# A change to a kernel

A Trainium2 kernel in Tile for eight cores. Each change is traced through the code before it is run; then its result is given, and at the end why.

## The inputs

From the reference program:

~~~python
D_MODEL = 1024
BATCH = 1
SEQ = 1024
DEPTH = 2
GRID_W = 64
CTX_LEN = 256
HEAD_DIM = 64
EPS = 1e-6
NEG_INF = -1e30
A_HEADS = 8
A_KV_HEADS = 2
A_GROUP = A_HEADS // A_KV_HEADS
A_WINDOW = 128
A_BLOCK = 128
A_WIDTH = A_HEADS * HEAD_DIM
A_KV_WIDTH = A_KV_HEADS * HEAD_DIM
ROPE_BASE = 10000.0
B_GROUPS = 4
B_WIDTH = B_GROUPS * HEAD_DIM
CONV_W = 3
R_HEADS = 4
R_WIDTH = R_HEADS * HEAD_DIM
R_CHUNK = 128
F_GROUPS = 4
F_WIDTH = F_GROUPS * HEAD_DIM
N_BRANCH = 4
IN_NAMES = ("a_q", "a_k", "a_v", "a_z", "b_u", "b_b", "b_c", "b_z", "r_q", "r_k", "r_v", "r_z", "f_u", "f_z", "merge")
IN_SIZES = (A_WIDTH, A_KV_WIDTH, A_KV_WIDTH, A_WIDTH, B_WIDTH, B_WIDTH, B_WIDTH, B_WIDTH,
            R_WIDTH, R_WIDTH, R_WIDTH, R_WIDTH, F_WIDTH, F_WIDTH, N_BRANCH * D_MODEL)
IN_WIDTH = sum(IN_SIZES)
CTX_KV_NAMES = ("a_k", "a_v", "r_k", "r_v")
kernel_name = "hybrid_gated_branch_diffusion_trunk"
_drawn_inputs = setup_float32
def setup_float32(seed: int = 0) -> dict:
    key = jax.random.key(0)
    ks = jax.random.split(key, 18)
    f32 = jnp.float32
    def nrm(k, shape, scale):
        return jax.random.normal(k, shape, f32) * scale
    decay_base = jnp.log(2.0 ** (5.0 + jnp.arange(R_HEADS, dtype=f32)) - 1.0)
    return {
        "x": nrm(ks[0], (BATCH, SEQ, D_MODEL), 1.0),
        "c": nrm(ks[1], (BATCH, D_MODEL), 1.0),
        "ctx": nrm(ks[2], (BATCH, CTX_LEN, D_MODEL), 1.0),
        "c_ctx": nrm(ks[3], (D_MODEL,), 1.0),
        "w_ada": nrm(ks[4], (DEPTH, D_MODEL, 3 * D_MODEL), 0.5 * D_MODEL ** -0.5),
        "b_ada": nrm(ks[5], (DEPTH, 3 * D_MODEL), 0.02),
        "norm_pre": 1.0 + nrm(ks[6], (DEPTH, D_MODEL), 0.05),
        "norm_post": 1.0 + nrm(ks[7], (DEPTH, D_MODEL), 0.05),
        "w_in": nrm(ks[8], (DEPTH, D_MODEL, IN_WIDTH), D_MODEL ** -0.5),
        "attn_sink": nrm(ks[9], (DEPTH, A_HEADS), 0.5),
        "conv_w": nrm(ks[10], (DEPTH, CONV_W, B_WIDTH), CONV_W ** -0.5),
        "conv_b": nrm(ks[11], (DEPTH, B_WIDTH), 0.02),
        "ret_decay": decay_base + nrm(ks[12], (DEPTH, 2, R_HEADS), 0.1),
        "w_o_attn": nrm(ks[13], (DEPTH, A_WIDTH, D_MODEL), A_WIDTH ** -0.5),
        "w_o_conv": nrm(ks[14], (DEPTH, B_WIDTH, D_MODEL), B_WIDTH ** -0.5),
        "w_o_ret": nrm(ks[15], (DEPTH, R_WIDTH, D_MODEL), R_WIDTH ** -0.5),
        "w_o_fourier": nrm(ks[16], (DEPTH, F_WIDTH, D_MODEL), F_WIDTH ** -0.5),
        "w_out": nrm(ks[17], (DEPTH, D_MODEL, D_MODEL), D_MODEL ** -0.5),
    }
def setup_float32(seed=0):
    import zlib
    import numpy as np
    out = dict(_drawn_inputs(seed))
    spreads = {}
    factors = {'norm_post': 2.73, 'attn_sink': 8.0, 'conv_b': 8.0}
    for name, (base, spread) in spreads.items():
        noise = np.random.default_rng([zlib.crc32(name.encode()), seed]).standard_normal(out[name].shape)
        drawn = base * np.exp(spread * noise) if base else spread * noise
        out[name] = __import__('jax').numpy.asarray(drawn.astype(out[name].dtype))
    for name, factor in factors.items():
        out[name] = (out[name] * factor).astype(out[name].dtype)
    return out
def setup_inputs():
    return {k: jnp.asarray(v).astype(jnp.bfloat16) for k, v in setup_float32(0).items()}
~~~

## The kernel

This version passes the check below. Parts that the changes do not touch are left out, as marked.

~~~python
import numpy as np
import ml_dtypes
import concourse.bass as bass
import concourse.tile as tile
from concourse import mybir
F32 = mybir.dt.float32
BF16 = mybir.dt.bfloat16
I32 = mybir.dt.int32
AF = mybir.ActivationFunctionType
ALU = mybir.AluOpType
AX = mybir.AxisListType
GROUPS = [list(range(8))]
RING = 8
EPS = 1e-6
BIG_NEG = -1e30
R8 = ("core_a", "core_b", "hbm")
OFF = dict(a_q=0, a_kv=512, a_z=768, b_u=1280, b_b=1536, b_c=1792, b_z=2048,
           r_q=2304, r_k=2560, r_v=2816, r_z=3072, f_u=3328, f_z=3584, merge=3840)
def input_shard_spec():
    return {
        "x": (None, R8, None),
        "ctx": (None, R8, None),
        "w_ada": (None, None, R8),
        "b_ada": (None, R8),
        "w_o_attn": (None, None, R8),
        "w_o_conv": (None, None, R8),
        "w_o_ret": (None, None, R8),
        "w_o_fourier": (None, None, R8),
    }
T1 = dict(mask=(0, 256), cos=(256, 128), sin=(384, 128), dft=(512, 2048), dftc=(2560, 128))
T1W = 2688
T2 = {}
_o = 0
for _n, _w in (("eU", 16), ("mU", 16), ("ekw", 2), ("ekc", 4), ("eD", 256), ("mD", 256),
               ("eDc", 128), ("mDc", 128), ("exi", 256), ("halo", 4)):
    T2[_n] = (_o, _w)
    _o += _w
T2W = _o
def _tables():
    t1 = np.zeros((8, 128, T1W), np.float64)
    t2 = np.zeros((8, 128, T2W), np.float64)
    p = np.arange(128)
    inv = 10000.0 ** (-np.arange(0, 32, 2) / 32.0)
# ... lines 44 to 51 left out
        row, col = n // 64, n % 64
# ... lines 53 to 73 left out
        def put(name, v):
            o, w = T2[name]
            t2[c][:, o:o + w] = np.asarray(v).reshape(-1, w) if np.ndim(v) > 1 else v
        s = np.arange(8)
        eU = np.stack([np.maximum(128 * (c - 1 - s), 0), np.maximum(128 * (s - c - 1), 0)])
        mU = np.stack([(s < c) * 1.0, (s > c) * 1.0])
# ... lines 80 to 84 left out
        mm, cc = p[:, None], p[None, :]
# ... lines 86 to 106 left out
def kernel(tc, ins, outs):
    nc = tc.nc
    t1_np, t2_np, cb_np, cf_np = _tables()
    t1_d = nc.inline_tensor(t1_np, name="tab_core_bf")
    t2_d = nc.inline_tensor(t2_np, name="tab_core_f32")
    cb_d = nc.inline_tensor(cb_np, name="tab_const_bf")
    cf_d = nc.inline_tensor(cf_np, name="tab_const_f32")
    pid = nc.partition_id()
    prev = (pid + 7) % 8
    nxt = (pid + 1) % 8
    colw = (pid + pid // 2 + (pid + 3) // 8 + ((pid + 2) // 8) * 2 + (pid + 1) // 8) * 256
    import contextlib
    with contextlib.ExitStack() as es:
        cpool = es.enter_context(tc.sbuf_pool(name="const", bufs=1))
        apool = es.enter_context(tc.sbuf_pool(name="act", bufs=1))
        wpool = es.enter_context(tc.sbuf_pool(name="wts", bufs=1))
        tpool = es.enter_context(tc.sbuf_pool(name="tmp", bufs=2))
        psum = es.enter_context(tc.psum_pool(name="ps", bufs=1))
        def pj():
            return psum.tile([128, 512], F32, name="pj", bufs=2)
        def ax(dt=F32):
            return psum.tile([128, 512 if dt == F32 else 1024], dt, name="ax" if dt == F32 else "axb", tag="ax", bufs=2)
        def sc():
            return psum.tile([128, 1024], F32, name="sc", bufs=2)
        warm = cpool.tile([128, 4], F32, name="warm")
        nc.vector.memset(warm[:], 1.0)
        nc.scalar.activation(warm[:, 1:2], warm[:, 0:1], AF.Tanh)
        cT = cpool.tile([128, 2, 8], BF16, name="cT")
        nc.sync.dma_start(out=cT[:, 0, :], in_=ins["c"][0, :].rearrange("(p j) -> p j", j=8))
        nc.sync.dma_start(out=cT[:, 1, :], in_=ins["c_ctx"][:].rearrange("(p j) -> p j", j=8))
        def ring(name):
            return wpool.tile([128, 2048], BF16, name=name, tag="ring", bufs=RING)
        def load_ada(l):
            src = ins["w_ada"][l].rearrange("(p j) c -> p j c", j=8)
            r = []
            for hf in range(2):
                t = ring("wada")[:, 0:1536].rearrange("p (j c) -> p j c", j=4)
                nc.sync.dma_start(out=t, in_=src[:, 4 * hf:4 * hf + 4, :])
                r.append(t)
            return r
        wada = [load_ada(0), None]
        xrow = apool.tile([128, 1024], BF16, name="xrow", tag="kwc")
        crow = apool.tile([32, 1024], BF16, name="crow", tag="th")
        cb = cpool.tile([128, 896], BF16, name="cb")
        nc.scalar.dma_start(out=cb[:], in_=cb_d[:, :])
        nc.scalar.dma_start(out=xrow[:], in_=ins["x"][0])
        nc.scalar.dma_start(out=crow[:], in_=ins["ctx"][0])
        def load_bada(l):
            t = tpool.tile([1, 384], BF16, name="bada", tag=("rot", "zth")[l], bufs=1)
            nc.sync.dma_start(out=t[:], in_=ins["b_ada"][l, :].unsqueeze(0))
            return t
        bada = [load_bada(0), None]
        vrow = cpool.tile([48, 128], BF16, name="vrow")
        nc.sync.dma_start(out=vrow[0:16, :], in_=ins["norm_pre"][:, :].rearrange("l (t p) -> (l t) p", p=128))
        nc.sync.dma_start(out=vrow[16:32, :], in_=ins["norm_post"][:, :].rearrange("l (t p) -> (l t) p", p=128))
        nc.sync.dma_start(out=vrow[32:44, :], in_=ins["conv_w"][:, :, :].rearrange("l w (t p) -> (l w t) p", p=128))
        nc.sync.dma_start(out=vrow[44:48, :], in_=ins["conv_b"][:, :].rearrange("l (t p) -> (l t) p", p=128))
        t1 = cpool.tile([128, T1W], BF16, name="t1")
        t2 = cpool.tile([128, T2W], F32, name="t2")
        rdec = cpool.tile([128, 16], BF16, name="rdec")
        cf = cpool.tile([128, 128], F32, name="cf")
        sinkr = cpool.tile([1, 16], BF16, name="sinkr")
        sinkc = cpool.tile([4, 2], BF16, name="sinkc")
        def load_tables1():
            nc.sync.dma_start(out=t1[:, 0:512], in_=t1_d[bass.ds(pid, 1)].squeeze(0)[:, 0:512])
            nc.sync.dma_start(out=rdec[:], in_=ins["ret_decay"][:, :, :].rearrange("l d h -> (l d h)").partition_broadcast(128))
        def load_tables2():
            nc.sync.dma_start(out=t2[:], in_=t2_d[bass.ds(pid, 1)].squeeze(0))
            nc.sync.dma_start(out=cf[:], in_=cf_d[:, 128:256])
        def load_tables3():
            nc.sync.dma_start(out=sinkr[:], in_=ins["attn_sink"][:, :].rearrange("l h -> (l h)").unsqueeze(0))
            for b in range(2):
                nc.sync.dma_start(out=sinkc[2 * b:2 * b + 2, :], in_=ins["attn_sink"][0, :].rearrange("(g u b) -> b u g", u=2, b=2)[b])
            nc.sync.dma_start(out=t1[:, 512:T1W], in_=t1_d[bass.ds(pid, 1)].squeeze(0)[:, 512:T1W])
        ident = cb[:, 0:128]
        cd_t, sd_t = cb[:, 128:256], cb[:, 256:384]
        bones_b = cb[:, 384:512]
# ... lines 184 to 187 left out
        onesrow = cpool.tile([1, 128], BF16, name="onesrow")
        nc.vector.memset(onesrow[:], 1.0)
        def t1s(name):
            o, w = T1[name]
            return t1[:, o:o + w]
        def t2s(name):
            o, w = T2[name]
            return t2[:, o:o + w]
        def wchunk(l, off):
            t = ring("wc")[:].rearrange("p (k c) -> p k c", k=8)
            nc.sync.dma_start(out=t, in_=ins["w_in"][l].rearrange("(k p) c -> p k c", p=128)[:, :, bass.ds(off, 256)])
            return t
        W = [dict() for _ in range(2)]
        def load_weights(l):
            w = W[l]
            for n in ("a_kv", "r_k", "r_v", "f_u"):
                w[n] = wchunk(l, OFF[n])
            if l == 0:
                load_tables1()
            for n in ("b_u", "b_c"):
                w[n] = wchunk(l, OFF[n])
            if l == 0:
                load_tables2()
            w["r_q"] = wchunk(l, OFF["r_q"])
            w["col"] = wchunk(l, colw)
            if l == 0:
                load_tables3()
            wm = [ring("wm")[:].rearrange("p (k i c) -> p k i c", k=8, i=2) for _ in range(2)]
            src = ins["w_in"][l].rearrange("(k p) c -> p k c", p=128)
            for i in range(4):
                nc.sync.dma_start(out=wm[i // 2][:, :, i % 2, :], in_=src[:, :, bass.ds(pid * 128 + (OFF["merge"] + 1024 * i), 128)])
            w["m"] = wm
            if l == 0:
                wada[1] = load_ada(1)
            wo = wpool.tile([128, 10, 128], BF16, name="wo", bufs=1)
            for n, o, m in (("w_o_attn", 0, 4), ("w_o_conv", 4, 2), ("w_o_ret", 6, 2), ("w_o_fourier", 8, 2)):
                nc.sync.dma_start(out=wo[:, o:o + m, :], in_=ins[n][l].rearrange("(t p) c -> p t c", p=128))
            w["o"] = wo
            w["out"] = []
            for j in range(4):
                t = ring("wout")[:].rearrange("p (k c) -> p k c", k=2)
                nc.sync.dma_start(out=t, in_=ins["w_out"][l].rearrange("(k p) c -> p k c", p=128)[:, 2 * j:2 * j + 2, :])
                w["out"].append(t)
        load_weights(0)
        cf32 = cpool.tile([128, 16], F32, name="cf32")
        cth = cpool.tile([128, 16], F32, name="cth")
        csil = cpool.tile([128, 2, 8], BF16, name="csil")
# ... lines 235 to 238 left out
        with tc.issue_after(cth_i.ins):
            nc.scalar.activation(warm[:, 2:3], warm[:, 0:1], AF.Sqrt)
        modc = cpool.tile([128, 2, 24, 2], F32, name="modc")
        modin = cpool.tile([128, 2, 6], F32, name="modin")
        modr = [cpool.tile([128, 8, 6], F32, name=f"modr{l}") for l in range(2)]
        def buffers_a(l):
            n = 160 if l == 0 else 128
            b = dict(hTall=apool.tile([128, 8, 8 * n], BF16, name="hTall", tag="big"),
                     r2=apool.tile([128, 8, 2 * n], BF16, name="r2"),
                     g1ca=apool.tile([128, 8, 264], BF16, name="g1ca"),
                     g1xa=apool.tile([128, 8, 768], BF16, name="g1xa"))
            if l == 0:
                b["mod0"] = modr[0]
            return b
        def buffers_b(l):
            n = 160 if l == 0 else 128
            b = dict(ysB=apool.tile([128, 8, 6 * n], BF16, name="ysB"),
                     ysA=apool.tile([128, 8, 4 * n], BF16, name="ysA", tag="g1xa"),
                     tot0=apool.tile([128, 8, 64], BF16, name="tot0"),
                     tot64=apool.tile([128, 8, 64], BF16, name="tot64"))
            if l == 0:
                b["mod1"] = modr[1]
                b["tot128"] = apool.tile([128, 8, 32], BF16, name="tot128")
            return b
        class Exchange:
            def __init__(self, outs_):
                self.b = outs_
                self.es = contextlib.ExitStack()
                self.cc = self.es.enter_context(tc.collective(replica_groups=GROUPS, shared_outs=[t[:] for t in outs_.values()], sems=len(outs_)))
                self.n = 0
            def send(self, name, src, **kw):
                t = self.b[name]
                sem = self.cc.sems[self.n]
                self.n += 1
                inc = self.cc.remote_dma_broadcast_einops(t[:], src, remote_sem=sem, **(kw or dict(repeat="R p f -> S p R f" if len(src.shape) == 2 else "R p k f -> S p R (k f)")))
                self.cc.wait_inc(sem, inc, acquire=[t[:]])
                return t
            def close(self):
                self.es.close()
        X = Exchange(buffers_a(0))
        def ada(l):
            ps = ax()
            for t in range(3):
                for j in range(8):
                    nc.tensor.matmul(ps[:, 2 * t:2 * t + 2], lhsT=wada[l][j // 4][:, j % 4, t * 128:(t + 1) * 128], rhs=csil[:, :, j],
                                     start=(j == 0), stop=False)
                nc.tensor.matmul(ps[:, 2 * t:2 * t + 2], lhsT=bada[l][:, t * 128:(t + 1) * 128], rhs=onesrow[:, 0:2],
                                 start=False, stop=True)
            nc.vector.tensor_copy(out=modin[:, l], in_=ps[:, 0:6])
            X.send(f"mod{l}", modin[:, l])
        vps = ax(BF16)
        nc.tensor.transpose(vps[:, 0:48], vrow[:], ident[0:48, 0:48])
        vcol = cpool.tile([128, 48], F32, name="vcol")
        nc.vector.tensor_copy(out=vcol[:], in_=vps[:, 0:48])
        ada(0)
        xT = apool.tile([128, 8, 160], F32, name="xT", bufs=1)
        xps = ax(BF16)
        for t in range(8):
            nc.tensor.transpose(xps[:, t * 128:(t + 1) * 128], xrow[:, t * 128:(t + 1) * 128], ident)
        nc.vector.tensor_copy(out=xT[:, :, 0:128], in_=xps[:].rearrange("p (t n) -> p t n", t=8))
        cps = ax(BF16)
        for t in range(8):
            nc.tensor.transpose(cps[:, t * 32:(t + 1) * 32], crow[:, t * 128:(t + 1) * 128], ident[0:32, 0:32])
        nc.vector.tensor_copy(out=xT[:, :, 128:160], in_=cps[:, 0:256].rearrange("p (t n) -> p t n", t=8))
        smod = cpool.tile([128, 2, 8, 2], F32, name="smod")
        gmod = cpool.tile([128, 2, 8, 2], F32, name="gmod")
        def mods(l):
            nc.vector.tensor_copy(out=modc[:, l].rearrange("p g c -> p (g c)"), in_=modr[l][:].rearrange("p r f -> p (r f)"))
            nc.vector.scalar_tensor_tensor(out=smod[:, l], in0=modc[:, l, 8:16, :], scalar=1.0,
                                           in1=vcol[:, l * 8:l * 8 + 8].unsqueeze(2).to_broadcast([128, 8, 2]),
                                           op0=ALU.add, op1=ALU.mult)
            nc.vector.tensor_tensor(out=gmod[:, l], in0=modc[:, l, 16:24, :],
                                    in1=vcol[:, 16 + l * 8:16 + l * 8 + 8].unsqueeze(2).to_broadcast([128, 8, 2]), op=ALU.mult)
        mods(0)
        lgB = cpool.tile([128, 16], F32, name="lgB")
        tA = cpool.tile([128, 16], F32, name="tA")
        tB = cpool.tile([128, 16], F32, name="tB")
        lgP = cpool.tile([128, 2, 2, 2], F32, name="lgP")
        lgBv = lgB[:].rearrange("p (l d h) -> p l d h", l=2, d=2)
        sm = cpool.tile([128, 2, 56], F32, name="sm")
        wU = sm[:, :, 0:32].rearrange("p l (s a d) -> p l s a d", s=8, a=2)
        wkw = sm[:, :, 32:40].rearrange("p l (d h) -> p l d h", d=2)
        wkc = sm[:, :, 40:56].rearrange("p l (d k h) -> p l d k h", d=2, k=2)
        XI = cpool.tile([128, 2, 2, 2, 128], BF16, name="XI")
        DT = cpool.tile([128, 2, 4, 128], BF16, name="DT")
        DTc = cpool.tile([128, 4, 64], BF16, name="DTc")
        def decay_logs():
            nc.vector.tensor_scalar(out=tA[:], in0=rdec[:], scalar1=-1.0, scalar2=None, op0=ALU.mult)
            nc.vector.tensor_tensor(out=tA[:], in0=tA[:], in1=rdec[:], op=ALU.min)
            nc.scalar.activation(tB[:], tA[:], AF.Exp)
            nc.scalar.activation(tB[:], tB[:], AF.Ln, bias=1.0)
            nc.vector.tensor_scalar(out=tA[:], in0=rdec[:], scalar1=0.0, scalar2=None, op0=ALU.min)
            nc.vector.tensor_tensor(out=lgB[:], in0=tA[:], in1=tB[:], op=ALU.subtract)
            lv = lgB[:].rearrange("p (l d a b) -> p l d a b", l=2, d=2, a=2)
            for l in range(2):
                for b in range(2):
                    nc.vector.tensor_copy(out=lgP[b * 64:(b + 1) * 64, l], in_=lv[b * 64:(b + 1) * 64, l, :, :, b])
        def decay_small(l):
            eU = t2s("eU").rearrange("p (d s) -> p d s", d=2)
            mU = t2s("mU").rearrange("p (d s) -> p d s", d=2)
            ekc = t2s("ekc").rearrange("p (d k) -> p d k", d=2)
            for d in range(2):
                nc.vector.tensor_tensor(out=wU[:, l, :, :, d], in0=eU[:, d, :].unsqueeze(2).to_broadcast([128, 8, 2]),
# ... lines 342 to 344 left out
            nc.vector.tensor_tensor(out=wkw[:, l], in0=t2s("ekw").unsqueeze(2).to_broadcast([128, 2, 4]), in1=lgBv[:, l], op=ALU.mult)
# ... lines 346 to 349 left out
        def decay_big(l):
# ... lines 351 to 356 left out
            ed = apool.tile([128, 2, 4, 128], F32, name="ed", tag=("th", "Uw")[l])
# ... lines 358 to 362 left out
            if l == 0:
                edc = apool.tile([128, 2, 4, 64], F32, name="edc", tag="Uw")
# ... lines 365 to 371 left out
        def rstd_from(ps_ap, shape, eps, name):
            v = tpool.tile(shape, F32, name=name + "v", tag="rsv", bufs=1)
            y = tpool.tile(shape, F32, name=name + "y", tag="rsy", bufs=1)
            t = tpool.tile(shape, F32, name=name + "t", tag="rst", bufs=1)
# ... lines 376 to 380 left out
            for _ in range(3):
                nc.vector.tensor_tensor(out=t[:], in0=y[:], in1=y[:], op=ALU.mult)
                nc.vector.scalar_tensor_tensor(out=t[:], in0=t[:], scalar=-0.5, in1=v[:], op0=ALU.mult, op1=ALU.mult)
                nc.vector.scalar_tensor_tensor(out=y[:], in0=t[:], scalar=1.5, in1=y[:], op0=ALU.add, op1=ALU.mult)
            return y
        def rstd_sqrt(ms_ap, n, eps, name):
            y = tpool.tile([128, 160], F32, name=name, tag="rsq", bufs=2)
            nc.scalar.activation(y[:, 0:n], ms_ap, AF.Sqrt, bias=epsc[eps])
            nc.vector.reciprocal(out=y[:, 0:n], in_=y[:, 0:n])
            return y
        epsc = {}
        for ec, ev in enumerate((EPS, 16 * EPS)):
            e_t = cpool.tile([128, 1], F32, name=f"eps{ec}")
            nc.vector.memset(e_t[:], ev)
            epsc[ev] = e_t[:]
        def ms_matmul(sq, n):
            ms = ax()
            for t in range(8):
                nc.tensor.matmul(ms[:, 0:n], lhsT=ones_b, rhs=sq[:, t, 0:n], start=(t == 0), stop=(t == 7))
            return ms[:, 0:n]
        def new_sq():
            return apool.tile([128, 8, 160], BF16, name="sq", tag="ctall", bufs=1)
        SHUF = [(i + 16) % 32 for i in range(32)]
        def rope(dsts, src, T):
            rot = tpool.tile([128, 6, 128], BF16, name="rot", bufs=1)
            m1 = tpool.tile([128, 6, 128], BF16, name="rm1", bufs=1)
            nc.vector.stream_shuffle(out=rot[:, 0:T], in_=src, mask=SHUF)
            nc.vector.tensor_tensor(out=m1[:, 0:T], in0=src, in1=t1s("cos").unsqueeze(1).to_broadcast([128, T, 128]), op=ALU.mult)
            nc.vector.tensor_tensor(out=rot[:, 0:T], in0=rot[:, 0:T], in1=t1s("sin").unsqueeze(1).to_broadcast([128, T, 128]), op=ALU.mult)
            for dst, a, b in dsts:
                nc.vector.tensor_tensor(out=dst, in0=m1[:, a:b], in1=rot[:, a:b], op=ALU.add)
        for l in range(2):
            upd = l == 0
            NR = 160 if upd else 128
            w = W[l]
            if l == 0:
                sq = new_sq()
                for hf in range(2):
                    sl = slice(4 * hf, 4 * hf + 4)
                    nc.scalar.activation(sq[:, sl], xT[:, sl], AF.Square)
            rs = rstd_sqrt(ms_matmul(sq, 160), 160, EPS, "pre")
            hT = apool.tile([128, 8, 160], BF16, name="hT", bufs=1)
            xn = apool.tile([128, 8, 160], F32, name="xn", tag="Uw", bufs=1)
            for hf in range(2):
                sl = slice(4 * hf, 4 * hf + 4)
                nc.vector.tensor_tensor(out=xn[:, sl], in0=xT[:, sl], in1=rs[:].unsqueeze(1).to_broadcast([128, 4, 160]), op=ALU.mult)
            tmpc = tpool.tile([128, 8, 32], F32, name="tmpc", bufs=1)
            nc.vector.tensor_tensor(out=tmpc[:], in0=xn[:, :, 128:160], in1=smod[:, l, :, 1:2].to_broadcast([128, 8, 32]), op=ALU.mult)
            nc.vector.tensor_tensor(out=hT[:, :, 128:160], in0=tmpc[:], in1=modc[:, l, 0:8, 1:2].to_broadcast([128, 8, 32]), op=ALU.add)
            for t in range(8):
                if t % 3 != 2:
                    h_i = nc.scalar.activation(hT[:, t, 0:128], xn[:, t, 0:128], AF.Identity, scale=smod[:, l, t, 0:1], bias=modc[:, l, t, 0:1])
                else:
                    nc.vector.tensor_scalar(out=hT[:, t, 0:128], in0=xn[:, t, 0:128], scalar1=smod[:, l, t, 0:1],
                                            scalar2=modc[:, l, t, 0:1], op0=ALU.mult, op1=ALU.add)
            with tc.issue_after(h_i.ins):
                nc.scalar.activation(warm[:, 1:2], warm[:, 0:1], AF.Exp)
            hTall = X.send("hTall", hT[:, :, 0:NR])
            def proj(wt, n=NR):
                ps = pj()
                for c in range(2):
                    for k in range(8):
                        nc.tensor.matmul(ps[:, c * n:(c + 1) * n], lhsT=wt[:, k, c * 128:(c + 1) * 128], rhs=hT[:, k, 0:n], start=(k == 0), stop=(k == 7))
                return ps[:, 0:2 * n].rearrange("p (c n) -> p c n", c=2)
            NT = 8 if upd else 6
            g1c = apool.tile([128, 264], BF16, name="g1c")
            ctv = g1c[:, 0:256].rearrange("p (y n) -> p y n", y=8)
            kr_in = apool.tile([128, 5, 128], BF16, name="kr_in")
            avr = apool.tile([128, 128], BF16, name="avr")
# ... lines 450 to 457 left out
            rvT = apool.tile([128, 2, 128], BF16, name="rvT")
# ... lines 459 to 461 left out
            fuT = apool.tile([128, 2, 128], BF16, name="fuT")
# ... lines 463 to 466 left out
            bu = apool.tile([128, 2, 160], BF16, name="bu")
            ps = proj(w["b_u"])
            nc.scalar.copy(bu[:, :, 0:NR], ps)
            cu = apool.tile([128, 2, 130], F32, name="cu")
            cuc = apool.tile([128, 2, 34], F32, name="cuc")
# ... lines 472 to 486 left out
            g1x = apool.tile([128, 768], BF16, name="g1x")
            rkT = apool.tile([128, 2, 128], BF16, name="rkT")
# ... lines 489 to 492 left out
            rkr = apool.tile([128, 256], BF16, name="rkr")
            rvr = apool.tile([128, 256], BF16, name="rvr")
# ... lines 495 to 497 left out
            kw = apool.tile([128, 2, 256], BF16, name="kw")
# ... lines 499 to 509 left out
            nc.vector.tensor_copy(out=uv[64:128], in_=upv[64:128, :, 64:128])
            g1xa = X.send("g1xa", g1x[:])
            ps = proj(w["r_q"])
            nc.scalar.copy(kr_in[:, 3:5, :], ps[:, :, 0:128])
            rqc = apool.tile([128, 2, 32], BF16, name="rqc")
            if upd:
                nc.vector.tensor_copy(out=rqc[:], in_=ps[:, :, 128:160])
            q_ro = apool.tile([128, 6, 128], BF16, name="q_ro")
            rope([(q_ro[:, 4:6], 0, 2)], kr_in[:, 3:5], 2)
            hav = hTall[:].rearrange("p s (k n) -> p s k n", k=8)
            p2 = apool.tile([128, 8, 2, NR], BF16, name="p2", tag="Uw")
            chunks = [(0, 64), (64, 64)] + ([(128, 32)] if upd else [])
            for ci, (r0, wd) in enumerate(chunks):
                for c in range(2):
                    ps = pj()
                    for k in range(8):
                        nc.tensor.matmul(ps[:, 0:8 * wd], lhsT=w["col"][:, k, c * 128:(c + 1) * 128], rhs=hav[:, :, k, r0:r0 + wd],
                                         start=(k == 0), stop=(k == 7))
                    pv = ps[:, 0:8 * wd].rearrange("p (s n) -> p s n", s=8)
                    if c == 0:
                        nc.scalar.copy(p2[:, :, c, r0:r0 + wd], pv)
                    else:
                        nc.vector.tensor_copy(out=p2[:, :, c, r0:r0 + wd], in_=pv)
            r2 = X.send("r2", p2[:].rearrange("p s c n -> p s (c n)"), rearrange="R p S f -> S p R f")
            r2v = r2[:].rearrange("p r (c n) -> p (r c) n", c=2)
            rope([(q_ro[:, 0:4], 0, 4)], r2v[:, 0:4, 0:128], 4)
            qc = r2v[:, 0:4, 128:160] if upd else None
            bb = r2v[:, 8:10]
            ys = apool.tile([128, 10, 160], BF16, name="ys")
            zs = apool.tile([128, 10, 160], BF16, name="zs")
            for a, b, o in ((10, 16, 4), (4, 8, 0)):
                n = b - a
                th_ = tpool.tile([128, 6, 160], BF16, name="zth", bufs=1)
# ... lines 543 to 550 left out
            cv = apool.tile([128, 2, 160], F32, name="cv", tag="yr")
# ... lines 552 to 564 left out
            def ctxT(y, kt):
                return ctall[:, y, kt * 128:(kt + 1) * 128]
            ctall = apool.tile([128, 8, 256], BF16, name="ctall")
            nc.vector.tensor_copy(out=ctall[:, 0:NT].rearrange("p y (s n) -> p y s n", s=8),
                                  in_=g1ca[:, :, 0:NT * 32].rearrange("p s (y n) -> p y s n", y=NT))
            kall = apool.tile([128, 640], BF16, name="kall")
            ksw = apool.tile([128, 640], BF16, name="ksw")
            vall = apool.tile([128, 5, 128], BF16, name="vall")
# ... lines 573 to 577 left out
            rkc = apool.tile([128, 2, 256], BF16, name="rkc")
            rvc = apool.tile([128, 2, 256], BF16, name="rvc")
# ... lines 580 to 598 left out
            kwc = apool.tile([128, 2, 2, 256], BF16, name="kwc")
            for d in range(2):
                for kt in range(2):
                    nc.gpsimd.tensor_tensor(out=kwc[:, d, kt].rearrange("p (h e) -> p h e", h=4),
                                            in0=rkc[:, kt].rearrange("p (h e) -> p h e", h=4),
                                            in1=wkc[:, l, d, kt, :].unsqueeze(2).to_broadcast([128, 4, 64]), op=ALU.mult)
            Uw = apool.tile([128, 9, 256], BF16, name="Uw")
            nc.gpsimd.tensor_tensor(out=Uw[:, 0:8].rearrange("p s (a e) -> p s a e", a=4),
                                    in0=g1xa[:, :, 512:768].rearrange("p s (a e) -> p s a e", a=4),
                                    in1=wU[:, l].rearrange("p s a d -> p s (a d)").unsqueeze(3).to_broadcast([128, 8, 4, 64]), op=ALU.mult)
            cp = ax()
            for a in range(2):
                for d in range(2):
# ... lines 612 to 621 left out
            Rt = apool.tile([128, 2, 2, 64], BF16, name="Rt")
            nc.scalar.copy(Rt[:].rearrange("p a d e -> p (a d e)"), rp[:, 0:256])
            qxi = apool.tile([128, 2, 2, 128], BF16, name="qxi")
            for d in range(2):
                nc.vector.tensor_tensor(out=qxi[:, d], in0=q_ro[:, 4:6], in1=XI[:, l, d], op=ALU.mult)
            sT = apool.tile([128, 4, 128], BF16, name="sT")
            sTv = sT[:].rearrange("p (a b) n -> p a b n", a=2)
            DTv = DT[:, l].rearrange("p (a b) n -> p a b n", a=2)
            for b in range(2):
                P = slice(b * 64, (b + 1) * 64)
# ... lines 632 to 635 left out
            if upd:
                sTc = apool.tile([128, 4, 64], BF16, name="sTc")
                sTcv = sTc[:].rearrange("p (a b) n -> p a b n", a=2)
                DTcv = DTc[:].rearrange("p (a b) n -> p a b n", a=2)
                for b in range(2):
                    P = slice(b * 64, (b + 1) * 64)
# ... lines 642 to 649 left out
            for h in range(4):
                a, b = h // 2, h % 2
                P = slice(b * 64, (b + 1) * 64)
# ... lines 653 to 659 left out
            yr = apool.tile([128, 2, 160], F32, name="yr")
# ... lines 661 to 666 left out
            y2 = apool.tile([128, 2, 160], BF16, name="y2")
# ... lines 668 to 681 left out
            PQ = apool.tile([128, 2, 256], BF16, name="PQ")
            nc.scalar.copy(PQ[:], fp[:].rearrange("p (c n) -> p c n", c=2))
            if upd:
                fuc = apool.tile([128, 2, 256], BF16, name="fuc")
# ... lines 686 to 696 left out
                PQc = apool.tile([128, 2, 64], BF16, name="PQc")
# ... lines 698 to 708 left out
            X = Exchange(buffers_b(l))
            ysB = X.send("ysB", ys[:, 4:10, 0:NR])
            def softmax_T(s_ps, n, kts, dst):
                nm = tpool.tile([128, 1], F32, name="nm", bufs=4)
                nc.vector.tensor_reduce(out=nm[:], in_=s_ps, op=ALU.max, axis=AX.X, negate=True)
                p = tpool.tile([128, 641], BF16, name="p", bufs=2)
                ss = tpool.tile([128, 1], F32, name="ss", bufs=4)
                nc.scalar.activation(p[:, 0:n], s_ps, AF.Exp, bias=nm[:], accum_out=ss[:])
                nc.vector.reciprocal(out=ss[:], in_=ss[:])
                pn = tpool.tile([128, 256], BF16, name="pn", bufs=1)
# ... lines 719 to 723 left out
            if upd:
                qcc = apool.tile([128, 4, 32], BF16, name="qcc")
                nc.gpsimd.tensor_copy(out=qcc[:], in_=qc)
                oc = ax()
                for g in range(2):
                    P = slice(g * 64, (g + 1) * 64)
                    s_ps = sc()
                    for b in range(2):
                        B = slice(b * 64, (b + 1) * 64)
# ... lines 733 to 736 left out
                    pTc = tpool.tile([128, 5, 128], BF16, name="pT", bufs=2)
# ... lines 738 to 744 left out
            for t in range(4):
                orw = tpool.tile([128, 128], BF16, name="orw", bufs=2)
                for b in range(2):
                    h = 2 * t + b
                    g = h // 4
                    B = slice(b * 64, (b + 1) * 64)
                    G = slice(g * 64, (g + 1) * 64)
# ... lines 752 to 757 left out
                    nm = tpool.tile([128, 1], F32, name="nm", bufs=4)
                    nc.vector.tensor_reduce(out=nm[:], in_=s_ps[:, 0:641], op=ALU.max, axis=AX.X, negate=True)
                    p = tpool.tile([128, 641], BF16, name="p", bufs=2)
                    ss = tpool.tile([128, 1], F32, name="ss", bufs=4)
# ... lines 762 to 765 left out
                    pT = tpool.tile([128, 5, 128], BF16, name="pT", bufs=2)
# ... lines 767 to 775 left out
                    nc.vector.tensor_scalar(out=orw[:, B], in0=o_ps[:, 0:64], scalar1=ss[:], scalar2=None, op0=ALU.mult)
                ot = ax(BF16)
                nc.tensor.transpose(ot[:, 0:128], orw[:], ident)
                nc.vector.tensor_tensor(out=ys[:, t, 0:128], in0=ot[:, 0:128], in1=zs[:, t, 0:128], op=ALU.mult)
            ysA = X.send("ysA", ys[:, 0:4, 0:NR])
            if l == 0:
                bada[1] = load_bada(1)
                ada(1)
                mods(1)
                with tc.issue_after(h_i.ins):
                    decay_small(1)
            th = apool.tile([128, 4, 1280], BF16, name="th", tag="th")
# ... lines 788 to 803 left out
            totT = apool.tile([128, 8, 160], BF16, name="totT")
            def branch(i, lo, hi, r0, wd, c0, dst):
                n = 8 * wd
                ps = pj()
                for t in range(lo, hi):
                    src = yav[:, :, t, r0:r0 + wd] if t < 4 else ybv[:, :, t - 4, r0:r0 + wd]
                    nc.tensor.matmul(ps[:, 0:n], lhsT=w["o"][:, t, :], rhs=src, start=(t == lo), stop=(t == hi - 1))
                nc.vector.scalar_tensor_tensor(out=dst, in0=th[:, i, c0:c0 + n], scalar=1.0, in1=ps[:, 0:n], op0=ALU.add, op1=ALU.mult)
# ... lines 812 to 817 left out
            for (r0, wd), c0 in zip(chunks, cols):
                n = 8 * wd
                branch(0, 0, 4, r0, wd, c0, th[:, 0, c0:c0 + n])
                tot = tpool.tile([128, 512], BF16, name="tot", bufs=2)
# ... lines 822 to 825 left out
            if upd:
                X = Exchange(buffers_a(1))
            else:
                X = Exchange(dict(oall=apool.tile([128, 8, 1024], BF16, name="oall", tag="big")))
            s_i = nc.scalar.activation(warm[:, 3:4], totT[:, 0, 0:1], AF.Sqrt, scale=0.0, bias=1.0)
            if l == 0:
                load_weights(1)
            sq = new_sq()
            yg = apool.tile([128, 8, 160], F32, name="yg", tag="Uw", bufs=1)
            for t0, tn in ((0, 3), (3, 3), (6, 2)):
# ... lines 836 to 856 left out
            else:
                xo = apool.tile([128, 8, 128], BF16, name="xo", tag="kw")
# ... lines 859 to 865 left out
        orow = apool.tile([128, 1024], BF16, name="orow", tag="kwc")
# ... lines 867 to 875 left out
~~~

## The check

Each version is built for the chip and then run in the instruction-level simulator with its race detector on. The run must end, and the outputs must be finite and agree with the reference within bounds. A version can fail by a data race, a semaphore race, a deadlock, NaN or inf, wrong values, a read of memory that it has not written, or a refusal by the build. The simulator fills memory that was never written with NaN and refuses most reads of bytes that still belong to an earlier tile. Tile gives a tile its slot at its first write; tiles of one tag take their slots in the order in which the code first writes them, while other ready work may be reordered; a deadlock over slots is found when the kernel is built.

## Change 1, to the kernel above

~~~diff
--- before.py
+++ after.py
@@ -31,11 +31,12 @@
 T1W = 2688
 T2 = {}
 _o = 0
-for _n, _w in (("eU", 16), ("mU", 16), ("ekw", 2), ("ekc", 4), ("eD", 256), ("mD", 256),
-               ("eDc", 128), ("mDc", 128), ("exi", 256), ("halo", 4)):
+for _n, _w in (("eU", 16), ("mU", 16), ("ekw", 2), ("ekc", 4), ("halo", 4), ("eD", 256), ("mD", 256),
+               ("eDc", 128), ("mDc", 128), ("exi", 256)):
     T2[_n] = (_o, _w)
     _o += _w
 T2W = _o
+T2S = 42
 def _tables():
     t1 = np.zeros((8, 128, T1W), np.float64)
     t2 = np.zeros((8, 128, T2W), np.float64)
@@ -144,6 +145,8 @@
                 nc.sync.dma_start(out=t, in_=src[:, 4 * hf:4 * hf + 4, :])
                 r.append(t)
             return r
+        rdec = cpool.tile([128, 16], BF16, name="rdec")
+        nc.sync.dma_start(out=rdec[:], in_=ins["ret_decay"][:, :, :].rearrange("l d h -> (l d h)").partition_broadcast(128))
         wada = [load_ada(0), None]
         xrow = apool.tile([128, 1024], BF16, name="xrow", tag="kwc")
         crow = apool.tile([32, 1024], BF16, name="crow", tag="th")
@@ -152,32 +155,35 @@
         nc.scalar.dma_start(out=xrow[:], in_=ins["x"][0])
         nc.scalar.dma_start(out=crow[:], in_=ins["ctx"][0])
         def load_bada(l):
-            t = tpool.tile([1, 384], BF16, name="bada", tag=("rot", "zth")[l], bufs=1)
+            t = tpool.tile([1, 384], BF16, name="bada", tag=("rot", "bada1")[l], bufs=1)
             nc.sync.dma_start(out=t[:], in_=ins["b_ada"][l, :].unsqueeze(0))
             return t
         bada = [load_bada(0), None]
+        def pace(dma, trigger):
+            tc.add_manual_dep(dma.ins, trigger.ins.name, mybir.DependencyInfo(mybir.DependencyClass.Sync, mybir.DependencyReason.DATA),
+                              reason="weights behind the exchange")
         vrow = cpool.tile([48, 128], BF16, name="vrow")
-        nc.sync.dma_start(out=vrow[0:16, :], in_=ins["norm_pre"][:, :].rearrange("l (t p) -> (l t) p", p=128))
+        nc.scalar.dma_start(out=vrow[0:16, :], in_=ins["norm_pre"][:, :].rearrange("l (t p) -> (l t) p", p=128))
         nc.sync.dma_start(out=vrow[16:32, :], in_=ins["norm_post"][:, :].rearrange("l (t p) -> (l t) p", p=128))
         nc.sync.dma_start(out=vrow[32:44, :], in_=ins["conv_w"][:, :, :].rearrange("l w (t p) -> (l w t) p", p=128))
         nc.sync.dma_start(out=vrow[44:48, :], in_=ins["conv_b"][:, :].rearrange("l (t p) -> (l t) p", p=128))
         t1 = cpool.tile([128, T1W], BF16, name="t1")
         t2 = cpool.tile([128, T2W], F32, name="t2")
-        rdec = cpool.tile([128, 16], BF16, name="rdec")
         cf = cpool.tile([128, 128], F32, name="cf")
         sinkr = cpool.tile([1, 16], BF16, name="sinkr")
         sinkc = cpool.tile([4, 2], BF16, name="sinkc")
+        nc.sync.dma_start(out=t2[:, 0:T2S], in_=t2_d[bass.ds(pid, 1)].squeeze(0)[:, 0:T2S])
         def load_tables1():
             nc.sync.dma_start(out=t1[:, 0:512], in_=t1_d[bass.ds(pid, 1)].squeeze(0)[:, 0:512])
-            nc.sync.dma_start(out=rdec[:], in_=ins["ret_decay"][:, :, :].rearrange("l d h -> (l d h)").partition_broadcast(128))
         def load_tables2():
-            nc.sync.dma_start(out=t2[:], in_=t2_d[bass.ds(pid, 1)].squeeze(0))
+            r = nc.sync.dma_start(out=t2[:, T2S:T2W], in_=t2_d[bass.ds(pid, 1)].squeeze(0)[:, T2S:T2W])
             nc.sync.dma_start(out=cf[:], in_=cf_d[:, 128:256])
-        def load_tables3():
             nc.sync.dma_start(out=sinkr[:], in_=ins["attn_sink"][:, :].rearrange("l h -> (l h)").unsqueeze(0))
             for b in range(2):
                 nc.sync.dma_start(out=sinkc[2 * b:2 * b + 2, :], in_=ins["attn_sink"][0, :].rearrange("(g u b) -> b u g", u=2, b=2)[b])
-            nc.sync.dma_start(out=t1[:, 512:T1W], in_=t1_d[bass.ds(pid, 1)].squeeze(0)[:, 512:T1W])
+            return r
+        def load_tables3():
+            return nc.sync.dma_start(out=t1[:, 512:T1W], in_=t1_d[bass.ds(pid, 1)].squeeze(0)[:, 512:T1W])
         ident = cb[:, 0:128]
         cd_t, sd_t = cb[:, 128:256], cb[:, 256:384]
         bones_b = cb[:, 384:512]
@@ -195,30 +201,27 @@
             return t2[:, o:o + w]
         def wchunk(l, off):
             t = ring("wc")[:].rearrange("p (k c) -> p k c", k=8)
-            nc.sync.dma_start(out=t, in_=ins["w_in"][l].rearrange("(k p) c -> p k c", p=128)[:, :, bass.ds(off, 256)])
-            return t
+            d = nc.sync.dma_start(out=t, in_=ins["w_in"][l].rearrange("(k p) c -> p k c", p=128)[:, :, bass.ds(off, 256)])
+            return t, d
         W = [dict() for _ in range(2)]
-        def load_weights(l):
+        P1 = ("a_kv", "r_k", "r_v", "f_u", "b_u", "b_c", "r_q")
+        def load_p1(l, names):
+            first = None
+            for n in names:
+                W[l][n], d = wchunk(l, colw if n == "col" else OFF[n])
+                first = first or d
+            return first
+        def load_wm(l, j):
+            t = ring("wm")[:].rearrange("p (k i c) -> p k i c", k=8, i=2)
+            src = ins["w_in"][l].rearrange("(k p) c -> p k c", p=128)
+            first = None
+            for i in range(2):
+                d = nc.sync.dma_start(out=t[:, :, i, :], in_=src[:, :, bass.ds(pid * 128 + (OFF["merge"] + 1024 * (2 * j + i)), 128)])
+                first = first or d
+            W[l].setdefault("m", []).append(t)
+            return first
+        def load_out(l):
             w = W[l]
-            for n in ("a_kv", "r_k", "r_v", "f_u"):
-                w[n] = wchunk(l, OFF[n])
-            if l == 0:
-                load_tables1()
-            for n in ("b_u", "b_c"):
-                w[n] = wchunk(l, OFF[n])
-            if l == 0:
-                load_tables2()
-            w["r_q"] = wchunk(l, OFF["r_q"])
-            w["col"] = wchunk(l, colw)
-            if l == 0:
-                load_tables3()
-            wm = [ring("wm")[:].rearrange("p (k i c) -> p k i c", k=8, i=2) for _ in range(2)]
-            src = ins["w_in"][l].rearrange("(k p) c -> p k c", p=128)
-            for i in range(4):
-                nc.sync.dma_start(out=wm[i // 2][:, :, i % 2, :], in_=src[:, :, bass.ds(pid * 128 + (OFF["merge"] + 1024 * i), 128)])
-            w["m"] = wm
-            if l == 0:
-                wada[1] = load_ada(1)
             wo = wpool.tile([128, 10, 128], BF16, name="wo", bufs=1)
             for n, o, m in (("w_o_attn", 0, 4), ("w_o_conv", 4, 2), ("w_o_ret", 6, 2), ("w_o_fourier", 8, 2)):
                 nc.sync.dma_start(out=wo[:, o:o + m, :], in_=ins[n][l].rearrange("(t p) c -> p t c", p=128))
@@ -228,7 +231,7 @@
                 t = ring("wout")[:].rearrange("p (k c) -> p k c", k=2)
                 nc.sync.dma_start(out=t, in_=ins["w_out"][l].rearrange("(k p) c -> p k c", p=128)[:, 2 * j:2 * j + 2, :])
                 w["out"].append(t)
-        load_weights(0)
+        load_p1(0, P1[0:2])
         cf32 = cpool.tile([128, 16], F32, name="cf32")
         cth = cpool.tile([128, 16], F32, name="cth")
         csil = cpool.tile([128, 2, 8], BF16, name="csil")
@@ -236,8 +239,19 @@
         nc.vector.tensor_scalar(out=cf32[:], in0=cT[:].rearrange("p a j -> p (a j)"), scalar1=0.5, scalar2=None, op0=ALU.mult)
         nc.vector.scalar_tensor_tensor(out=csil[:].rearrange("p a j -> p (a j)"), in0=cth[:], scalar=1.0, in1=cf32[:],
                                        op0=ALU.add, op1=ALU.mult)
+        lgB = cpool.tile([128, 16], F32, name="lgB")
+        tA = cpool.tile([128, 16], F32, name="tA")
+        tB = cpool.tile([128, 16], F32, name="tB")
+        nc.vector.tensor_scalar(out=tA[:], in0=rdec[:], scalar1=-1.0, scalar2=None, op0=ALU.mult)
+        nc.vector.tensor_tensor(out=tA[:], in0=tA[:], in1=rdec[:], op=ALU.min)
         with tc.issue_after(cth_i.ins):
+            ex_i = nc.scalar.activation(tB[:], tA[:], AF.Exp)
+        with tc.issue_after(ex_i.ins):
+            ln_i = nc.scalar.activation(tB[:], tB[:], AF.Ln, bias=1.0)
+        with tc.issue_after(ln_i.ins):
             nc.scalar.activation(warm[:, 2:3], warm[:, 0:1], AF.Sqrt)
+        nc.vector.tensor_scalar(out=tA[:], in0=rdec[:], scalar1=0.0, scalar2=None, op0=ALU.min)
+        nc.vector.tensor_tensor(out=lgB[:], in0=tA[:], in1=tB[:], op=ALU.subtract)
         modc = cpool.tile([128, 2, 24, 2], F32, name="modc")
         modin = cpool.tile([128, 2, 6], F32, name="modin")
         modr = [cpool.tile([128, 8, 6], F32, name=f"modr{l}") for l in range(2)]
@@ -286,20 +300,26 @@
                                  start=False, stop=True)
             nc.vector.tensor_copy(out=modin[:, l], in_=ps[:, 0:6])
             X.send(f"mod{l}", modin[:, l])
+        xT = apool.tile([128, 8, 160], F32, name="xT", bufs=1)
+        xps = ax(BF16)
+        for t in range(8):
+            nc.tensor.transpose(xps[:, t * 128:(t + 1) * 128], xrow[:, t * 128:(t + 1) * 128], ident)
+        sq = apool.tile([128, 8, 160], BF16, name="sq", tag="ctall")
+        nc.scalar.activation(sq[:, :, 0:128], xps[:].rearrange("p (t n) -> p t n", t=8), AF.Square)
+        nc.vector.tensor_copy(out=xT[:, :, 0:128], in_=xps[:].rearrange("p (t n) -> p t n", t=8))
+        cps = ax(BF16)
+        for t in range(8):
+            nc.tensor.transpose(cps[:, t * 32:(t + 1) * 32], crow[:, t * 128:(t + 1) * 128], ident[0:32, 0:32])
+        nc.vector.tensor_copy(out=xT[:, :, 128:160], in_=cps[:, 0:256].rearrange("p (t n) -> p t n", t=8))
+        nc.scalar.activation(sq[:, :, 128:160], cps[:, 0:256].rearrange("p (t n) -> p t n", t=8), AF.Square)
         vps = ax(BF16)
         nc.tensor.transpose(vps[:, 0:48], vrow[:], ident[0:48, 0:48])
         vcol = cpool.tile([128, 48], F32, name="vcol")
         nc.vector.tensor_copy(out=vcol[:], in_=vps[:, 0:48])
         ada(0)
-        xT = apool.tile([128, 8, 160], F32, name="xT", bufs=1)
-        xps = ax(BF16)
-        for t in range(8):
-            nc.tensor.transpose(xps[:, t * 128:(t + 1) * 128], xrow[:, t * 128:(t + 1) * 128], ident)
-        nc.vector.tensor_copy(out=xT[:, :, 0:128], in_=xps[:].rearrange("p (t n) -> p t n", t=8))
-        cps = ax(BF16)
-        for t in range(8):
-            nc.tensor.transpose(cps[:, t * 32:(t + 1) * 32], crow[:, t * 128:(t + 1) * 128], ident[0:32, 0:32])
-        nc.vector.tensor_copy(out=xT[:, :, 128:160], in_=cps[:, 0:256].rearrange("p (t n) -> p t n", t=8))
+        pace(load_p1(0, P1[2:4]), X.cc.last_trigger)
+        load_tables1()
+        load_p1(0, P1[4:] + ("col",))
         smod = cpool.tile([128, 2, 8, 2], F32, name="smod")
         gmod = cpool.tile([128, 2, 8, 2], F32, name="gmod")
         def mods(l):
@@ -310,9 +330,6 @@
             nc.vector.tensor_tensor(out=gmod[:, l], in0=modc[:, l, 16:24, :],
                                     in1=vcol[:, 16 + l * 8:16 + l * 8 + 8].unsqueeze(2).to_broadcast([128, 8, 2]), op=ALU.mult)
         mods(0)
-        lgB = cpool.tile([128, 16], F32, name="lgB")
-        tA = cpool.tile([128, 16], F32, name="tA")
-        tB = cpool.tile([128, 16], F32, name="tB")
         lgP = cpool.tile([128, 2, 2, 2], F32, name="lgP")
         lgBv = lgB[:].rearrange("p (l d h) -> p l d h", l=2, d=2)
         sm = cpool.tile([128, 2, 56], F32, name="sm")
@@ -323,12 +340,6 @@
         DT = cpool.tile([128, 2, 4, 128], BF16, name="DT")
         DTc = cpool.tile([128, 4, 64], BF16, name="DTc")
         def decay_logs():
-            nc.vector.tensor_scalar(out=tA[:], in0=rdec[:], scalar1=-1.0, scalar2=None, op0=ALU.mult)
-            nc.vector.tensor_tensor(out=tA[:], in0=tA[:], in1=rdec[:], op=ALU.min)
-            nc.scalar.activation(tB[:], tA[:], AF.Exp)
-            nc.scalar.activation(tB[:], tB[:], AF.Ln, bias=1.0)
-            nc.vector.tensor_scalar(out=tA[:], in0=rdec[:], scalar1=0.0, scalar2=None, op0=ALU.min)
-            nc.vector.tensor_tensor(out=lgB[:], in0=tA[:], in1=tB[:], op=ALU.subtract)
             lv = lgB[:].rearrange("p (l d a b) -> p l d a b", l=2, d=2, a=2)
             for l in range(2):
                 for b in range(2):
@@ -378,7 +389,7 @@
                                     op0=ALU.logical_shift_right)
             nc.vector.tensor_scalar(out=y[:].bitcast(I32), in0=t[:].bitcast(I32), scalar1=-1.0, scalar2=float(0x5F3759DF),
                                     op0=ALU.mult, op1=ALU.add)
-            for _ in range(3):
+            for _ in range(2):
                 nc.vector.tensor_tensor(out=t[:], in0=y[:], in1=y[:], op=ALU.mult)
                 nc.vector.scalar_tensor_tensor(out=t[:], in0=t[:], scalar=-0.5, in1=v[:], op0=ALU.mult, op1=ALU.mult)
                 nc.vector.scalar_tensor_tensor(out=y[:], in0=t[:], scalar=1.5, in1=y[:], op0=ALU.add, op1=ALU.mult)
@@ -413,11 +424,6 @@
             upd = l == 0
             NR = 160 if upd else 128
             w = W[l]
-            if l == 0:
-                sq = new_sq()
-                for hf in range(2):
-                    sl = slice(4 * hf, 4 * hf + 4)
-                    nc.scalar.activation(sq[:, sl], xT[:, sl], AF.Square)
             rs = rstd_sqrt(ms_matmul(sq, 160), 160, EPS, "pre")
             hT = apool.tile([128, 8, 160], BF16, name="hT", bufs=1)
             xn = apool.tile([128, 8, 160], F32, name="xn", tag="Uw", bufs=1)
@@ -436,6 +442,8 @@
             with tc.issue_after(h_i.ins):
                 nc.scalar.activation(warm[:, 1:2], warm[:, 0:1], AF.Exp)
             hTall = X.send("hTall", hT[:, :, 0:NR])
+            if l == 0:
+                pace(load_tables2(), X.cc.last_trigger)
             def proj(wt, n=NR):
                 ps = pj()
                 for c in range(2):
@@ -509,6 +517,9 @@
             nc.scalar.copy(uv[0:64], upv[0:64, :, 0:64])
             nc.vector.tensor_copy(out=uv[64:128], in_=upv[64:128, :, 64:128])
             g1xa = X.send("g1xa", g1x[:])
+            if l == 0:
+                pace(load_tables3(), X.cc.last_trigger)
+            pace(load_wm(l, 0), X.cc.last_trigger)
             ps = proj(w["r_q"])
             nc.scalar.copy(kr_in[:, 3:5, :], ps[:, :, 0:128])
             rqc = apool.tile([128, 2, 32], BF16, name="rqc")
@@ -531,6 +542,13 @@
                     else:
                         nc.vector.tensor_copy(out=p2[:, :, c, r0:r0 + wd], in_=pv)
             r2 = X.send("r2", p2[:].rearrange("p s c n -> p s (c n)"), rearrange="R p S f -> S p R f")
+            pace(load_wm(l, 1), X.cc.last_trigger)
+            if l == 0:
+                wada[1] = load_ada(1)
+                bada[1] = load_bada(1)
+            load_out(l)
+            if l == 0:
+                load_p1(1, P1 + ("col",))
             r2v = r2[:].rearrange("p r (c n) -> p (r c) n", c=2)
             rope([(q_ro[:, 0:4], 0, 4)], r2v[:, 0:4, 0:128], 4)
             qc = r2v[:, 0:4, 128:160] if upd else None
@@ -603,9 +621,10 @@
                                             in0=rkc[:, kt].rearrange("p (h e) -> p h e", h=4),
                                             in1=wkc[:, l, d, kt, :].unsqueeze(2).to_broadcast([128, 4, 64]), op=ALU.mult)
             Uw = apool.tile([128, 9, 256], BF16, name="Uw")
-            nc.gpsimd.tensor_tensor(out=Uw[:, 0:8].rearrange("p s (a e) -> p s a e", a=4),
-                                    in0=g1xa[:, :, 512:768].rearrange("p s (a e) -> p s a e", a=4),
-                                    in1=wU[:, l].rearrange("p s a d -> p s (a d)").unsqueeze(3).to_broadcast([128, 8, 4, 64]), op=ALU.mult)
+            for eng, a, b in ((nc.vector, 0, 5), (nc.gpsimd, 5, 8)):
+                eng.tensor_tensor(out=Uw[:, a:b].rearrange("p s (a e) -> p s a e", a=4),
+                                  in0=g1xa[:, a:b, 512:768].rearrange("p s (a e) -> p s a e", a=4),
+                                  in1=wU[:, l, a:b].rearrange("p s a d -> p s (a d)").unsqueeze(3).to_broadcast([128, b - a, 4, 64]), op=ALU.mult)
             cp = ax()
             for a in range(2):
                 for d in range(2):
@@ -779,7 +798,6 @@
                 nc.vector.tensor_tensor(out=ys[:, t, 0:128], in0=ot[:, 0:128], in1=zs[:, t, 0:128], op=ALU.mult)
             ysA = X.send("ysA", ys[:, 0:4, 0:NR])
             if l == 0:
-                bada[1] = load_bada(1)
                 ada(1)
                 mods(1)
                 with tc.issue_after(h_i.ins):
@@ -828,8 +846,6 @@
             else:
                 X = Exchange(dict(oall=apool.tile([128, 8, 1024], BF16, name="oall", tag="big")))
             s_i = nc.scalar.activation(warm[:, 3:4], totT[:, 0, 0:1], AF.Sqrt, scale=0.0, bias=1.0)
-            if l == 0:
-                load_weights(1)
             sq = new_sq()
             yg = apool.tile([128, 8, 160], F32, name="yg", tag="Uw", bufs=1)
             for t0, tn in ((0, 3), (3, 3), (6, 2)):
~~~

### Trace

1. The hunks in order.
- T2 is reordered: `halo` moves ahead of `eD`, and `T2S = 42` is added.
- The `rdec` tile and its DMA move to the front. `bada[1]` takes tag `bada1`. `pace` is new. The first `vrow` DMA goes to the scalar queue. `t2` is loaded in two parts.
- `load_tables2` gains the sink loads, and `load_tables3` keeps only the dft part of `t1`.
- `load_weights` splits into `load_p1`, `load_wm` and `load_out` (tags `ring`, `wo`).
- The decay logarithms (`tA`, `tB`, `lgB`) move out of `decay_logs` to the setup.
- The x and ctx transposes go before `vps` and `ada(0)`. `sq` is now computed from PSUM (tag `ax`, SBUF tag `ctall`).
- Newton steps drop from 3 to 2.
- Paced loads follow the sends mod0, hTall, g1xa and r2. `Uw` is split over two engines. The old `bada[1]` load and `load_weights(1)` go.

2. T2 offsets: eU 0–16, mU 16–32, ekw 32–34, ekc 34–38, halo 38–42, eD 42–298, mD 298–554, eDc 554–682, mDc 682–810, exi 810–1066. The cut at 42 falls on a boundary, and T2W stays 1066. `put` and `t2s` both look up `T2[name]`, so table and reader move together. The two DMAs cover 0:42 and 42:1066 with no gap.

3. Does anything read t2[:, 42:], `cf`, `sinkr` or the dft part before the code writes it? Those writes now stand after the hTall send and, for dft, after the g1xa send. The printed readers `decay_small` (eU, mU, ekw, ekc) use only the early part. The call `decay_big(0)` is in left-out lines. Between `def rstd_from` and the hTall send nothing is omitted and no call appears, so a call would have to be in lines 365 to 371 or after the send. That place cannot be settled from print. No printed line reads these bytes early: `sinkr` belongs to the attention and `dft` to the Fourier branch, and the `fp` result is evacuated at `nc.scalar.copy(PQ[:], fp[:]...)`, after both sends. This remains a residual risk.

4. `rdec` is now written before `tA = -rdec`. `tA` is read by `ex_i` and later overwritten by `min(rdec, 0)`. `tB` is written by Exp, rewritten by Ln and read by the subtract into `lgB`. All are whole-tile accesses that Tile orders, including the same-engine Exp to Ln. The Trainium skill's Vector engine page warns that a same-engine read after write needs a semaphore; these are Tile tiles and no critical section encloses them, so Tile emits it. The `issue_after` chain is cth_i, Exp, Ln, warm Sqrt. Exp needs `tA`, which needs only the `rdec` DMA, and nothing in that path needs a later ScalarE instruction, so there is no cycle.

5. Is the PSUM order of tag `ax` (two slots) sound? First writes are xps, cps, vps, then the ada `ps`. vps takes a slot once Square and the copy have read xps, or the two readers of cps have read that; ada takes the next slot freed. Those readers need only the `xrow`, `crow` and `cb` DMAs, and vps needs `vrow`, whose four DMAs are all earlier in the code. No holder waits for a later `ax` tile.

6. Square on ScalarE and the copy on VectorE both read xps, one 2 KiB bank, over the same partitions. The Trainium skill's PSUM page says that even read against read from two engines collides in one bank and quadrant. Tile serializes same-bank accesses by two engines within a tensor, and both instructions name the same tile. The same holds for cps. ScalarE may read bf16 from PSUM. The output `sq[:, :, 0:128]` plus `[:, :, 128:160]` fills all 160 columns that `ms_matmul(sq, 160)` reads. The values equal the squares of `xT`, which is a copy of the same PSUM. The last `new_sq()` uses the same tag and shape, and `ctall` at 2048 elements exceeds 1280.

7. Ring slots, eight of them. wada0 takes 1 and 2; a_kv and r_k take 3 and 4; r_v, f_u, b_u and b_c take 5 to 8; r_q and col are tiles 9 and 10 and need wada0 free. `ada(0)` precedes them and reads wada0 without needing r_q. Tiles 11 and 12 (`wm`) need two released tiles, a_kv and r_k, both projected before the g1xa send. Tiles 13 and 14 (wada1) follow r_v and f_u. Tiles 15 to 18 (wout) follow b_u, b_c, r_q and col; col's matmuls feed `p2`, before r2.

8. Tiles 19 to 26 are layer 1's eight chunks, whose code stands in the middle of layer 0. They need `wm`, wada1 and wout released: by `th`, `ada(1)` and the output projection of layer 0. Does any of those need tiles 19 to 26? `w = W[l]` is `W[0]`, and `load_p1(1, ...)` fills `W[1]`. Do they need a later sync DMA? bada[1], wada1, `wo` and wout are all issued before `load_p1(1)`, and the next printed sync loads belong to layer 1. So the wait is one way. In layer 1 tiles 27 and 28 follow a_kv and r_k, and 29 to 32 follow four more used chunks. `wo` with bufs=1 is rewritten in layer 1 after layer 0's `branch` calls.

9. Weights by name: P1 holds a_kv, r_k, r_v, f_u, b_u, b_c and r_q, with col added for both layers, which matches the old eight. `load_p1` stores the tile and returns the first DMA. `load_wm(l, j)` uses merge blocks 2j and 2j+1: for j=0 offsets 3840 and 4864, for j=1 5888 and 6912, as before. `setdefault("m", []).append(t)` gives the two-entry list in order, before `th`.

10. Can `pace` make a cycle? The r_v load waits for the mod0 trigger, which needs `modin`, hence wada0, bada[0], csil: all loads issued earlier. tables2 waits for hTall's trigger, which needs hT, `vcol` and mod0. tables3 and wm0 wait for g1xa's trigger; its inputs are the first chunks, tables1 and the early part of `t2`. wm1 waits for r2's trigger, which needs col. Every wait points backward. The send numbering in `Exchange` keeps its order, so each name keeps its semaphore. Whether `last_trigger` and `DependencyClass.Sync` exist the print does not show; the Trainium skill does not say.

11. `bada1` is a new tag, 768 bytes plus padding. It no longer shares `zth`, so its early load cannot hold the slot that `th_` needs in the z loop. `load_bada(1)` stands after r2 and before `ada(1)`.

12. `Uw` split: trips (vector, 0, 5) and (gpsimd, 5, 8) cover s = 0..7. The shapes are [128, 5, 4, 64] and [128, 3, 4, 64], with `wU[:, l, a:b]` contiguous in (a d). All operands are SBUF, so GpSimd is legal. The `a` left by this loop is reset by `for a in range(2)`. Entry 8 is handled elsewhere as before.

13. Are two Newton steps enough? The magic-constant seed is about 3.4% off at worst; the error goes to roughly 1.5·e², so 1.8e-3, then about 5e-6. That lies far below bf16 rounding of the values it scales.

14. Weighing: no printed step reaches a fault. The riskiest new access is the mid-layer `load_p1(1, P1 + ("col",))` into slots that layer 0 still holds; it is closed because its predecessors `load_ada(1)`, `load_bada(1)` and `load_out(l)` are issued first and layer 0 reads only `W[0]`. Residual doubt lies with the hidden call of `decay_big(0)` against `load_tables2`, and with the builder's names in `pace`. The forecast is a pass.

Verdict before the run: it passes the check (chance of passing: 80 in 100).

### Result

The version passed the check.

## Why change 1 passed

A near version deadlocked:

~~~text
concourse.bass_interp.DeadlockException: Deadlock detected!
Tile wo_1764 (needed by I-1765, InstDMACopy from kernel.py::227) is waiting for a slot of tag 'wo' (without tag= or offset=, a tile's tag is its name) of pool 'wts' (bufs=1); all of that tag's slots are held by wo_577.
Tile ysA_855 (needed by I-859, InstRemoteDMABroadcastHostgenTriggerAnt from kernel.py::281) is waiting for a slot of tag 'g1xa' of pool 'act' (bufs=1); all of that tag's slots are held by g1xa_176.
[cut]
~~~

From that version to this one:

~~~diff
--- before.py
+++ after.py
@@ -156,5 +156,5 @@
         nc.scalar.dma_start(out=crow[:], in_=ins["ctx"][0])
         def load_bada(l):
-            t = tpool.tile([1, 384], BF16, name="bada", tag=("rot", "zth")[l], bufs=1)
+            t = tpool.tile([1, 384], BF16, name="bada", tag=("rot", "bada1")[l], bufs=1)
             nc.sync.dma_start(out=t[:], in_=ins["b_ada"][l, :].unsqueeze(0))
             return t
~~~

The easiest place to break was `bada[1] = load_bada(1)`, moved to just after the r2 send, ahead of the z loop. The line that keeps it right is `tag=("rot", "bada1")[l]`.

With `"zth"` the tile would share the one slot of `th_` (`name="zth", bufs=1`). Tiles of one tag are first written in code order, so `bada[1]` would take it before the z loop's `th_`. It is freed only by the matmuls of `ada(1)`. Their `ps = ax()` comes, in the order of tag `ax`, behind attention tiles such as `ot = ax(BF16)`, which is read together with `zs`. The z loop, which needs `th_`, appears to produce `zs` (partly left out). The wait then closes on itself.

The message fits but does not print that pair. `ysA_855` waits for `g1xa_176`, and layer 1's `wo_1764` for `wo_577`, which layer 0's `branch` must still read. These are likely knock-on stalls, and the list is cut. The one differing line makes the shared `zth` slot the cause. The slot-order rule comes from the checker's description. Before change 1, `zth` was safe because the load stood after the ysA send.

The trace in hindsight. The forecast was right. Step 11 decided it: a separate tag means the early load "cannot hold the slot that `th_` needs in the z loop", which is the very fault of the near version. Step 14 ranked the layer 1 weight prefetch as the riskiest access instead.

Step 3 is false where it says that between `def rstd_from` and the hTall send "nothing is omitted": five lines, 376 to 380, are left out there, inside that function's body. Its point about the call of `decay_big(0)` is unaffected.

Step 3 rested on left-out lines, and step 10 on unseen builder names. The pass settles that no read met unwritten table bytes and that `last_trigger` and the Sync class were accepted. It settles nothing about a chip.

To carry over. When a load is moved earlier past the users of a tag with `bufs=1`, check which tile now takes the slot first, and whether its last reader depends on the tiles queued behind it.
